# A change to a kernel

A Trainium2 kernel in raw Bass. Each change is traced through the code before it is run; then its result is given, and at the end why.

## The inputs

From the reference program:

~~~python
D_MODEL = 1024
BATCH = 1
SEQ = 2048
DEPTH = 1
DEC_BATCH = 1
DEC_SEQ = 32
PAST_LEN = 128
CHUNK = 64
POOL_WIDTH = D_MODEL // 2
POOL_GROUPS = 4
POOL_GROUP_DIM = POOL_WIDTH // POOL_GROUPS
POOL_WINDOWS = (2, 4, 8, 16)
POOL_HIST = max(POOL_WINDOWS) - 1
GMLP_WIDTH = D_MODEL // 2
GMLP_HEADS = 4
GMLP_HEAD_DIM = GMLP_WIDTH // GMLP_HEADS
GMLP_CHUNK = 128
N_BRANCH = 2
IN_COLS = POOL_WIDTH + 2 * GMLP_WIDTH + N_BRANCH * D_MODEL
N_GROUPS = 4
EXPERTS_PER_GROUP = 4
N_EXPERTS = N_GROUPS * EXPERTS_PER_GROUP
TOP_K = 2
D_EXPERT = D_MODEL // 2
DISPATCH_BLOCK = 256
EPS = 1e-6
kernel_name = "hybrid_pool_gmlp_hmoe_stream_step"
_drawn_inputs = setup_inputs
def setup_inputs(seed: int = 0) -> dict:
    key = jax.random.key(seed)
    ks = jax.random.split(key, 24)
    f32 = jnp.float32
    nrm = lambda k, s, sc: jax.random.normal(k, s, f32) * sc
    return {
        "x_prompt": nrm(ks[0], (BATCH, SEQ, D_MODEL), 1.0),
        "x_sample": nrm(ks[1], (DEC_BATCH, DEC_SEQ, D_MODEL), 1.0),
        "state_pool": nrm(ks[2], (DEPTH, DEC_BATCH, POOL_HIST, POOL_WIDTH), 0.5),
        "g_mix": 1.0 + nrm(ks[3], (DEPTH, D_MODEL), 0.02),
        "w_in": nrm(ks[4], (DEPTH, D_MODEL, IN_COLS), D_MODEL ** -0.5),
        "w_pool": nrm(ks[5], (DEPTH, POOL_GROUPS, POOL_GROUP_DIM, POOL_GROUP_DIM), POOL_GROUP_DIM ** -0.5),
        "pool_scale": 1.0 + nrm(ks[6], (DEPTH, POOL_WIDTH), 0.1),
        "g_v": 1.0 + nrm(ks[7], (DEPTH, GMLP_WIDTH), 0.02),
        "w_spatial": nrm(ks[8], (DEPTH, GMLP_HEADS, GMLP_CHUNK, GMLP_CHUNK), GMLP_CHUNK ** -0.5),
        "b_spatial": 1.0 + nrm(ks[9], (DEPTH, GMLP_HEADS, GMLP_CHUNK), 0.1),
        "w_up_pool": nrm(ks[10], (DEPTH, POOL_WIDTH, D_MODEL), POOL_WIDTH ** -0.5),
        "w_up_gmlp": nrm(ks[11], (DEPTH, GMLP_WIDTH, D_MODEL), GMLP_WIDTH ** -0.5),
        "w_out": nrm(ks[12], (DEPTH, D_MODEL, D_MODEL), D_MODEL ** -0.5),
        "g_ffn": 1.0 + nrm(ks[13], (DEPTH, D_MODEL), 0.02),
        "w_group": nrm(ks[14], (DEPTH, D_MODEL, N_GROUPS), D_MODEL ** -0.5),
        "b_group": nrm(ks[15], (DEPTH, N_GROUPS), 0.01),
        "w_router": nrm(ks[16], (DEPTH, D_MODEL, N_EXPERTS), D_MODEL ** -0.5),
        "b_router": nrm(ks[17], (DEPTH, N_EXPERTS), 0.01),
        "w_gate": nrm(ks[18], (DEPTH, N_EXPERTS, D_MODEL, D_EXPERT), D_MODEL ** -0.5),
        "w_up": nrm(ks[19], (DEPTH, N_EXPERTS, D_MODEL, D_EXPERT), D_MODEL ** -0.5),
        "w_down": nrm(ks[20], (DEPTH, N_EXPERTS, D_EXPERT, D_MODEL), D_EXPERT ** -0.5),
        "g_final": 1.0 + nrm(ks[21], (D_MODEL,), 0.02),
    }
def setup_inputs(seed=0):
    import zlib
    import numpy as np
    out = dict(_drawn_inputs(seed))
    spreads = {}
    factors = {'g_v': 2.829, 'g_ffn': 2.739, 'b_group': 8.0, 'b_router': 6.377, 'g_final': 2.745}
    for name, (base, spread) in spreads.items():
        noise = np.random.default_rng([zlib.crc32(name.encode()), seed]).standard_normal(out[name].shape)
        drawn = base * np.exp(spread * noise) if base else spread * noise
        out[name] = __import__('jax').numpy.asarray(drawn.astype(out[name].dtype))
    for name, factor in factors.items():
        out[name] = (out[name] * factor).astype(out[name].dtype)
    return out
~~~

## The kernel

This version passes the check below. Parts that the changes do not touch are left out, as marked.

~~~python
from contextlib import ExitStack
import concourse.bass as bass
from concourse import mybir
F32 = mybir.dt.float32
F32R = mybir.dt.float32r
BF16 = mybir.dt.bfloat16
I32 = mybir.dt.int32
U32 = mybir.dt.uint32
ALU = mybir.AluOpType
ACT = mybir.ActivationFunctionType
AX = mybir.AxisListType.X
P = 128
D = 1024
KD = D // P
SEQ = 2048
SAMPLE = 32
HALF = 512
# ... lines 18 to 20 left out
GROUP = 512
TPG = GROUP // P
NPROMPT = SEQ // GROUP
NT = SEQ // P + 1
NG, EPG = 4, 4
NE = NG * EPG
BPE = (SEQ + SAMPLE + P - 1) // P
NSLOT = NE * BPE
MAXBLK = (2 * (SEQ + SAMPLE)) // P + NE + 1
# ... lines 30 to 34 left out
def products(nc, out, pairs):
    n = len(pairs)
    last = None
    for i, ((lh, ll), (rh, rl)) in enumerate(pairs):
        nc.tensor.matmul(out, lh, rh, start=(i == 0), stop=False)
        nc.tensor.matmul(out, lh, rl, start=False, stop=False)
        last = nc.tensor.matmul(out, ll, rh, start=False, stop=(i == n - 1))
    return last
def bank_uses(nt, nt_next, first):
    seq = []
    if not first:
        seq += [("u", m) for m in range(4)]
        for i in range(4):
            seq += [("ga", 2 * i), ("ga", 2 * i + 1), ("gb", 2 * i), ("gb", 2 * i + 1)]
            seq += [("P", 2 * i), ("Q", 2 * i), ("P", 2 * i + 1), ("Q", 2 * i + 1)]
    seq += [("x", t, c) for t in range(nt_next) for c in range(2)]
# ... lines 51 to 59 stand in the diff
LAST_P_USES, N_LAST_P = bank_uses(TPG, 1, False)
SAM_USES, N_SAM = bank_uses(1, 0, False)
assert N_PRO % 2 == N_MID % 2 == 0
N_USES = N_PRO + (NPROMPT - 1) * N_MID + N_LAST_P + N_SAM
def wait_apart(eng, s, value, passed):
    eng.wait_ge(s, value)
    eng.sem_inc(passed, 1)
class PhaseOne:
    def __init__(self, g):
        self.g = g
        static = isinstance(g, int)
        self.pro = static and g < 0
        self.nt = 0 if self.pro else (1 if static and g == NPROMPT else TPG)
        self.n = SAMPLE if static and g == NPROMPT else GROUP
        self.rows = SAMPLE if static and g == NPROMPT else P
        self.next = not (static and g == NPROMPT)
        self.nt2 = 0 if not self.next else (1 if static and g == NPROMPT - 1 else TPG)
        self.n2 = SAMPLE if static and g == NPROMPT - 1 else GROUP
        self.rows2 = SAMPLE if static and g == NPROMPT - 1 else P
        before_last = N_PRO + (NPROMPT - 1) * N_MID
        if self.pro:
# ... lines 81 to 87 left out
        self.before = None if self.pro else (
            (LAST_P_USES, N_LAST_P) if static and g == NPROMPT else (MID_USES, N_MID))
    @property
    def prev(self):
# ... lines 92 to 105 left out
def build(nc, x_prompt, x_sample, state_pool, g_mix, w_in, w_pool, pool_scale, g_v, w_spatial, b_spatial,
# ... lines 107 to 109 left out
    def sem(name):
        return outer.enter_context(nc.semaphore(name))
    def tiles(stack):
        def sb(name, shape, dt=F32):
            return stack.enter_context(nc.sbuf_tensor(name, shape, dt))
        return sb
    h_dram = nc.dram_tensor("h_rows", [SEQ + SAMPLE + P, D], F32).ap()
    hn_dram = nc.dram_tensor("hn_rows", [SEQ + SAMPLE + P, D], F32).ap()
    slot_dram = nc.dram_tensor("slot_table", [P * NSLOT, 2], I32).ap()
    with outer:
# ... lines 120 to 124 left out
        psum = [outer.enter_context(nc.psum_tensor(f"bank{b}", [P, 512], F32)) for b in range(8)]
# ... lines 126 to 129 left out
def phase_one(nc, v):
    sem, psum, ident, running, iota16 = (v[k] for k in ("sem", "psum", "ident", "running", "iota16"))
    x_prompt, x_sample = v["x_prompt"], v["x_sample"]
    w_in, w_out = v["w_in"], v["w_out"]
    h_dram, hn_dram, slot_dram = v["h_dram"], v["hn_dram"], v["slot_dram"]
    bankA = [psum[5], psum[6]]
    bankR, bankC = psum[4], psum[7]
    bankV = psum[0:4]
    stack = ExitStack()
    with stack:
        sb = v["tiles"](stack)
        xT = [sb("xT_hi", [P, KD, GROUP], F32R), sb("xT_lo", [P, KD, GROUP], F32R)]
        mg = [sb("mg_hi", [P, KD, GROUP], F32R), sb("mg_lo", [P, KD, GROUP], F32R)]
        with ExitStack() as shared:
            s1 = v["tiles"](shared)
            pa = [s1("pa_hi", [P, KH, GROUP], F32R), s1("pa_lo", [P, KH, GROUP], F32R)]
            pb = [s1("pb_hi", [P, KH, GROUP], F32R), s1("pb_lo", [P, KH, GROUP], F32R)]
        h = sb("h", [P, TPG, D])
        hn = sb("hn", [P, 2, D])
        hnT = sb("hnT", [P, KD, P])
        sb("shared_tail", [P, 4 * KH * GROUP - TPG * D - 2 * D - KD * P])
# ... lines 151 to 157 stand in the diff
        ext = sb("ext", [P, GROUP + 16])
        win = [sb("win0", [P, GROUP + 16]), sb("win1", [P, GROUP + 16])]
        dd = [m[:, 0:2, :] for m in mg]
        junk = sb("junk", [P, D], BF16)
        hist = [sb("hist_prompt", [P, 4, 16]), sb("hist_sample", [P, 4, 16])]
        state = vf[0:16, :]
        corr = sb("corr", [P, 4, 16])
        wp_raw = win[0][:, 0:HALF].rearrange("p (g d) -> p g d", g=4)
        wsp_raw = win[1][:, 0:HALF].rearrange("p (g d) -> p g d", g=4)
        wp = [sb("wp_hi", [P, 4, P], F32R), sb("wp_lo", [P, 4, P], F32R)]
        ws = [sb("ws_hi", [P, 4, P], F32R), sb("ws_lo", [P, 4, P], F32R)]
        bsp = sb("bsp", [P, 4, P])
        gv = sb("gv", [P, HALF])
        gmix = sb("gmix", [P, D])
        gffn = sb("gffn", [P, D])
# ... lines 173 to 178 left out
        ss = sb("ss", [P, 12])
        ms = sb("ms", [P, 12])
        rs = sb("rs", [P, 12])
# ... lines 182 to 193 left out
        exps = sb("exps", [P, TPG, NG + 1])
        parts = sb("parts", [P, 2, TPG])
        pay = sb("pay", [P, 2, TPG, 2], I32)
        dest_f = sb("dest_f", [P, 2, TPG])
        dest = sb("dest", [P, 2, TPG], I32)
# ... lines 199 to 205 stand in the diff
            "const_in", "const_tr", "const_ok", "setup", "dve_setup"))
        passed_pool, passed_dve = sem("passed_pool"), sem("passed_dve")
        raw_in = [sem("raw_in0"), sem("raw_in1")]
# ... lines 209 to 215 stand in the diff
        d_ok, d_hi, d_lo, pa_hi = sem("d_ok"), sem("d_hi"), sem("d_lo"), sem("pa_hi")
        pb_hi, pb_ok = sem("pb_hi"), sem("pb_ok")
        mix_ok, mg_hi, mg_ok = sem("mix_ok"), sem("mg_hi"), sem("mg_ok")
        res_in, o_full, h_part, h_ss, h_ms, h_rs, hn_ok, h_out = (sem(s) for s in (
            "res_in", "o_full", "h_part", "h_ss", "h_ms", "h_rs", "hn_ok", "h_out"))
        hn_out = [sem("hn_out0"), sem("hn_out1")]
        exps_in, exps_ok, spare_out = sem("exps_in"), sem("exps_ok"), sem("spare_out")
        lg_full, lg_ok, mask_ok, cum_full, dest_ok, scattered = (sem(s) for s in (
            "lg_full", "lg_ok", "mask_ok", "cum_full", "dest_ok", "scattered"))
        hist_full, hist_ok, hist_out = sem("hist_full"), sem("hist_ok"), sem("hist_out")
        def win_view(c0, k0, nk, width):
            return w_in[0, k0 * P:(k0 + nk) * P, c0:c0 + width].rearrange("(k p) n -> p k n", p=P)
        def panel_sources(i, pro):
            whole = lambda r: r[:, :, :]
            wide = lambda r: r[:, :, :].rearrange("p (k a) n -> p k (a n)", a=2)
            if pro:
                i += NPAN - PRE
            if i < 2:
                return [(whole, win_view(HALF + i * 256, 0, 8, 256))]
            if i < 14:
                j, kind = (i - 2) // 3, (i - 2) % 3
                if kind < 2:
                    return [(whole, win_view(3 * HALF + kind * D + j * 256, 0, 8, 256))]
# ... lines 239 to 250 left out
        def x_rows(ph, t, nxt=True):
            g = ph.g + 1 if nxt else ph.g
            if isinstance(g, int) and g == NPROMPT:
                return x_sample[0, :, :]
            return x_prompt[0, bass.ds(g * GROUP + t * P, P), :]
# ... lines 256 to 265 left out
        def full(eng, ph, *key):
            b, q = ph.use(*key)
            eng.wait_ge(a_full[b], q + 1)
            return b
        def freed(eng, ph, *key):
            b, q = ph.use(*key)
            eng.wait_ge(a_free[b], q + 1)
        def panel_done(eng, ph, i):
# ... lines 274 to 287 left out
            elif i == 19:
                eng.wait_ge(v_full, (ph.g + 1) * TPG + ph.nt2)
# ... lines 290 to 292 left out
            eng.wait_ge(a_full[b], q + 1)
# ... lines 294 to 296 left out
        def _(sp):
# ... lines 298 to 312 left out
            sp.wait_ge(setup, 1)
            sp.dma_start(state[1:16, :], v["state_pool"][0, 0, :, :]).then_inc(const_in, 16)
            with nc.allow_non_contiguous_dma(reason="short columns of constants"):
                for dst, src in consts:
                    sp.dma_start(dst, src).then_inc(const_in, 16)
            def load_panel(ph, i):
                par, n = ph.panel(i)
                if not (ph.pro and i < 2):
                    sp.wait_ge(w_lo, n - 1)
                for view, src in panel_sources(i, ph.pro):
                    sp.dma_start(view(raw[par]), src).then_inc(raw_in[par], 16)
            def store_h(ph, tiles):
                for t in tiles:
                    sp.wait_ge(hn_ok, ph.g * TPG + t + 1)
                    rows = bass.ds(ph.g * GROUP + t * P, ph.rows)
                    sp.dma_start(h_dram[rows, :], h[0:ph.rows, t, :]).then_inc(h_out, 16)
                    sp.dma_start(hn_dram[rows, :], hn[0:ph.rows, t % 2, :]).then_inc(hn_out[t % 2], 16)
            def body(ph):
                count = PRE if ph.pro else (NPAN if ph.next else NPAN - PRE)
                for i in range(count):
                    load_panel(ph, i)
                    if not ph.pro and i == 15:
                        panel_done(sp, ph, 13)
                        for t in range(ph.nt):
                            sp.dma_start(h[0:ph.rows, t, :], x_rows(ph, t, False)).then_inc(res_in, 16)
# ... lines 338 to 343 left out
                if isinstance(ph.g, int) and ph.g == NPROMPT - 1:
                    sp.wait_ge(vf_ok, NT)
                    sp.dma_start(v["new_v"][0, 0, :, :], vf[0:SAMPLE, :]).then_inc(v_out, 16)
            passes(sp, body)
            sp.wait_ge(v_out, 16)
            sp.wait_ge(h_out, 16 * NT)
            sp.wait_ge(hn_out[0], 16 + 16 * (2 * NPROMPT + 1))
            sp.wait_ge(hn_out[1], 16 + 16 * 2 * NPROMPT)
            for c, out in ((0, v["new_pool_prompt"]), (1, v["new_pool_sample"])):
                sp.wait_ge(hist_ok, c + 1)
                sp.dma_start(out[0, 0, :, :], histT[1:16, c, :]).then_inc(hist_out, 16)
            sp.wait_ge(hist_out, 32)
        @block.gpsimd
        def _(pool):
# ... lines 358 to 379 left out
            for rows in (h_dram, hn_dram):
                pool.dma_start(rows[SEQ + SAMPLE:SEQ + SAMPLE + P, :], zero_rows).then_inc(spare_out, 16)
            def rsqrt(ms_sem, value, rows, col, done):
                pool.wait_ge(ms_sem, value)
                nc.gpsimd.tensor_tensor(rs[0:rows, col:col + 1], ms[0:rows, col:col + 1], half_neg[0:rows, :],
                                        ALU.pow).then_inc(done, 1)
            def scatter(ph):
                pool.wait_ge(dest_ok, ph.g + 1)
                wait_apart(pool, scattered, 16 + 32 * TPG * ph.g, passed_pool)
                for t in range(ph.nt):
                    for c in range(2):
                        nc.gpsimd.indirect_dma_start(
                            out=slot_dram,
                            out_offset=bass.IndirectOffsetOnAxis(ap=dest[0:ph.rows, c, t:t + 1], axis=0),
# ... lines 394 to 411 stand in the diff
                    rsqrt(v_ms, first + t + 1, ph.rows2, 4 + t, v_rs)
                if not ph.next:
                    scatter(ph)
            passes(pool, body)
            pool.wait_ge(scattered, 16 + 32 * NT)
        @block.scalar
        def _(act):
# ... lines 419 to 424 left out
            def split(ph, i):
                par, n = ph.panel(i)
                loads = sum(len(panel_sources(q, ph.pro)) for q in range(par, i + 1, 2))
                act.wait_ge(raw_in[par], 16 * (loads if ph.pro else 2 + 13 * ph.g + loads))
                if not (ph.pro and i < 2):
                    panel_done(act, ph, i - 2)
                for q in range(4):
                    nc.scalar.activation(part(wh[par], q), part(raw[par], q), ACT.Copy).then_inc(w_hi, 1)
            def softmaxes(ph):
# ... lines 434 to 445 stand in the diff
                        for m in (2 * i, 2 * i + 1):
                            freed(act, ph, "u", m)
                            if m == 0:
                                act.wait_ge(hn_out[0], 32 * g + 16)
                                act.wait_ge(hn_out[1], 32 * g + 16)
                            nc.scalar.activation(pb[0][:, m, 0:n], win[m % 2][:, 0:n], ACT.Copy).then_inc(pb_hi, 1)
                    for i in range(4):
                        for kind, name in enumerate(("ga", "gb")):
                            split(ph, 3 + 3 * i + kind)
                            for c in range(2):
                                b = full(act, ph, name, 2 * i + c)
                                if kind == 0 and c == 0:
                                    if i:
                                        act.wait_ge(mg_ok, g * 8 + 2 * i)
                                    else:
# ... lines 461 to 466 stand in the diff
                            nc.scalar.activation(mg[0][:, m, 0:n], win[m % 2][:, 0:n], ACT.Copy).then_inc(mg_hi, 1)
                        if ph.prev and i == 1:
                            softmaxes(ph.prev)
# ... lines 470 to 478 stand in the diff
                                             bankA[b][:, :].rearrange("p (k i) -> p k i", k=4)[:, :, 0:r],
                                             ACT.Copy).then_inc(xT_hi, 1)
                    if t == min(1, ph.nt2 - 1):
                        split(ph, 1 if ph.pro else 16)
                if not ph.pro:
                    if not ph.next:
                        split(ph, 16)
                    split(ph, 17)
                    if ph.next:
                        split(ph, 18)
                    for t in range(ph.nt):
# ... lines 490 to 492 left out
                        nc.scalar.activation(junk[0:ph.rows, :], h[0:ph.rows, t, :], ACT.Square,
                                             accum_out=ss[0:ph.rows, 8 + t:9 + t]).then_inc(h_ss, 1)
                    if ph.next:
                        split(ph, 19)
                if ph.next:
                    split(ph, o + 2)
                for t in range(max(ph.nt, ph.nt2)):
                    r = ph.rows2
                    if t < ph.nt2:
                        act.wait_ge(v_full, first + t + 1)
                        nc.scalar.activation(junk[0:r, 0:HALF], bankV[t][0:r, :], ACT.Square,
                                             accum_out=ss[0:r, 4 + t:5 + t]).then_inc(v_ss, 1)
                    if t < ph.nt:
                        if t:
                            act.wait_ge(lg_full, TPG * g + t)
                        for c in range(2):
                            b = full(act, ph, "hn", t, c)
                            nc.scalar.activation(hnT[:, 4 * c:4 * c + 4, 0:ph.rows],
                                                 bankA[b][:, :].rearrange("p (k i) -> p k i", k=4)[:, :, 0:ph.rows],
                                                 ACT.Copy).then_inc(a_free[b], 1)
                    if t < ph.nt2:
                        act.wait_ge(vf_ok, first + t + 1)
# ... lines 515 to 519 left out
                def d_high(m):
# ... lines 521 to 523 left out
                    nc.scalar.activation(dd[0][:, m % 2, 0:n2], win[(m + 1) % 2][:, 0:n2], ACT.Copy).then_inc(d_hi, 1)
# ... lines 525 to 541 left out
        def _(dve):
            tt, ts, stt = nc.vector.tensor_tensor, nc.vector.tensor_scalar, nc.vector.scalar_tensor_tensor
            lo = lambda out, x, hi: tt(out, x, hi.bitcast(F32), ALU.subtract)
            dve.wait_ge(setup, 12)
            for m in range(4):
                ts(corr[:, m, :], iota16[:, :], 1.0, float(2 << m), ALU.add, ALU.min)
# ... lines 548 to 551 left out
            for m in range(4):
                ts(corr[:, m, :], corr[:, m, :], float(2 << m), None, ALU.mult)
# ... lines 554 to 560 left out
            nc.vector.tensor_copy(hist[1][:, :, :], bankA[0][:, 0:64].rearrange("p (g i) -> p g i", g=4))\
                .then_inc(dve_setup, 1)
            def split(ph, i):
                par, n = ph.panel(i)
                for q in range(4):
                    dve.wait_ge(w_hi, 4 * n + q + 1)
                    last = lo(part(wl[par], q), part(raw[par], q), part(wh[par], q))
                last.then_inc(w_lo, 1)
            def mean(ss_sem, value, rows, col, width, done):
# ... lines 570 to 581 stand in the diff
                    lo(xT[1][:, 4 * c:4 * c + 4, t * P:t * P + r],
                       bankA[b][:, :].rearrange("p (k i) -> p k i", k=4)[:, :, 0:r],
                       xT[0][:, 4 * c:4 * c + 4, t * P:t * P + r]).then_inc(a_free[b], 1)
            def add_residual(ph, half):
                r = ph.rows
                for t in range(ph.nt):
                    dve.wait_ge(res_in, 16 * (ph.g * TPG + ph.nt))
                    dve.wait_ge(o_full, ph.g * 2 * TPG + half * ph.nt + t + 1)
                    part = h[0:r, t, half * HALF:(half + 1) * HALF]
                    tt(part, bankV[t][0:r, :], part, ALU.add).then_inc(h_part, 1)
            def norm_h(ph, t):
                r, num = ph.rows, ph.g * TPG + t
                mean(h_ss, num + 1, r, 8 + t, D, h_ms)
                dve.wait_ge(h_rs, num + 1)
                if t >= 2:
                    dve.wait_ge(hn_out[t % 2], 16 + 32 * ph.g + 16)
                    full(dve, ph, "hn", t - 2, 1)
                stt(hn[0:r, t % 2, :], h[0:r, t, :], rs[0:r, 8 + t:9 + t], gffn[0:r, :], ALU.mult, ALU.mult)\
                    .then_inc(hn_ok, 1)
            def norm_v(ph, t):
                r, num = ph.rows2, (ph.g + 1) * TPG + t
                mean(v_ss, num + 1, r, 4 + t, HALF, v_ms)
                dve.wait_ge(v_rs, num + 1)
                stt(vf[0:r, :], bankV[t][0:r, :], rs[0:r, 4 + t:5 + t], gv[0:r, :], ALU.mult, ALU.mult)\
                    .then_inc(vf_ok, 1)
                dve.wait_ge(vn_hi, num + 1)
                lo(vn[1][0:r, t, :], vf[0:r, :], vn[0][0:r, t, :]).then_inc(vn_ok, 1)
            def logits(ph, t):
# ... lines 610 to 612 left out
                tt(lg[0:r, t, 8:24], bankR[0:r, 4:20], br[0:r, 4:20], ALU.add).then_inc(lg_ok, 1)
            def take_a(ph, m):
# ... lines 615 to 617 left out
                nc.vector.tensor_copy(ext[:, 16:16 + ph.n2], bankA[b][:, 0:ph.n2]).then_inc(a_free[b], 1)
            def pooled(ph, m):
                hs, n2 = (hist[1] if ph.n2 == SAMPLE else hist[0]), ph.n2
                end, src = n2 + 16, ext
                for level in range(m + 1):
                    s, dst = 1 << level, win[level % 2]
                    dve.drain()
                    tt(dst[:, 2 * s:end], src[:, 2 * s:end], src[:, s:end - s], ALU.add)
                    src = dst
                nc.vector.tensor_copy(hs[:, m, :], ext[:, n2:end])
                dve.drain()
                if ph.pro:
                    tt(src[:, 16:32], src[:, 16:32], corr[:, m, :], ALU.mult)
                    dve.drain()
                d = win[(m + 1) % 2][:, 0:n2]
                stt(d, src[:, 16:end], 1.0 / (2 << m), ext[:, 16:end], ALU.mult, ALU.subtract).then_inc(d_ok, 1)
                dve.wait_ge(d_hi, (ph.g + 1) * 4 + m + 1)
                lo(dd[1][:, m % 2, 0:n2], d, dd[0][:, m % 2, 0:n2]).then_inc(d_lo, 1)
            def pa_low(ph, m):
                b = full(dve, ph, "pm", m)
                dve.wait_ge(pa_hi, (ph.g + 1) * 4 + m + 1)
                stt(pa[1][:, m, 0:ph.n2], bankA[b][:, 0:ph.n2], pscale[:, m:m + 1], pa[0][:, m, 0:ph.n2].bitcast(F32),
# ... lines 640 to 648 stand in the diff
                for t in ts_:
                    nc.vector.max(best[0:r, t, :], lg[0:r, t, 0:8])
                dve.drain()
                for t in ts_:
                    nc.vector.max_index(besti[0:r, t, :], best[0:r, t, :], lg[0:r, t, 0:8])
# ... lines 654 to 656 left out
                tt(exps[0:r, 0:ph.nt, 0:NG], lg[0:r, 0:ph.nt, 0:NG],
# ... lines 658 to 662 left out
                ts(pen[0:r, :, :], inside[0:r, :, :], -NEG, NEG, ALU.mult, ALU.add)
                for t in ts_:
                    wide = inside[0:r, t, :].unsqueeze(2).broadcast_to([r, NG, EPG])
                    tt(el[0:r, t, :].rearrange("p (a b) -> p a b", a=NG),
                       lg[0:r, t, 8:24].rearrange("p (a b) -> p a b", a=NG), wide, ALU.mult)
# ... lines 668 to 688 left out
                tt(msum[0:r, 0:nt, :], mask[0:r, 0, 0:nt, :], mask[0:r, 1, 0:nt, :], ALU.add).then_inc(mask_ok, 1)
            def place(ph):
# ... lines 691 to 707 left out
                ts(parts[0:r, 1, 0:nt], second, 1.0, None, ALU.add)
# ... lines 709 to 712 left out
                tt(parts[0:r, 0, 0:nt], parts[0:r, 0, 0:nt], parts[0:r, 1, 0:nt], ALU.mult)
                dve.drain()
                stt(dest_f[0:r, :, 0:nt], low7[0:r, :, 0:nt], float(NSLOT), high7[0:r, :, 0:nt], ALU.mult, ALU.add)
# ... lines 716 to 718 left out
                which = slice(g * TPG, g * TPG + nt) if isinstance(g, int) else bass.ds(g * TPG, TPG)
# ... lines 720 to 723 left out
                tt(weight[:, 1, :], parts[0:r, 0, 0:nt], second, ALU.mult)
                for c in range(2):
                    last = stt(dest[0:r, c, 0:nt], rec[0:r, 0:nt, c], float(BPE), dest_f[0:r, c, 0:nt],
                               ALU.mult, ALU.add)
                last.then_inc(dest_ok, 1)
            def body(ph):
                g, n = ph.g, ph.n
# ... lines 731 to 736 stand in the diff
                        for m in (2 * i, 2 * i + 1):
                            b = full(dve, ph, "u", m)
                            t1 = win[m % 2][:, 0:n]
                            tt(t1, bankA[b][:, 0:n], S[:, m, 0:n], ALU.mult).then_inc(a_free[b], 1)
                            dve.wait_ge(pb_hi, g * 4 + m + 1)
# ... lines 742 to 753 stand in the diff
                                freed(dve, ph, gate, m)
                                b = full(dve, ph, name, m)
                                part = S[:, 2 * kind + c, 0:n]
                                tt(part, bankA[b][:, 0:n], part, ALU.mult).then_inc(a_free[b], 1)
                            dve.drain()
                            t1 = win[m % 2][:, 0:n]
                            tt(t1, S[:, c, 0:n], S[:, 2 + c, 0:n], ALU.add).then_inc(mix_ok, 1)
                            dve.wait_ge(mg_hi, g * 8 + m + 1)
                            lo(mg[1][:, m, 0:n], t1, mg[0][:, m, 0:n]).then_inc(mg_ok, 1)
                    split(ph, 15)
                for t in range(ph.nt2):
                    rows_of_x(ph, t)
                    if t == min(1, ph.nt2 - 1):
                        split(ph, 1 if ph.pro else 16)
                if not ph.pro:
                    if not ph.next:
                        split(ph, 16)
                    add_residual(ph, 0)
                    split(ph, 17)
                    if ph.next:
                        split(ph, 18)
# ... lines 775 to 779 left out
                if ph.next:
                    split(ph, o + 2)
                for t in range(max(ph.nt, ph.nt2)):
                    if t < ph.nt2:
                        norm_v(ph, t)
                    if t < ph.nt and (t < ph.nt - 1 or not ph.next):
                        logits(ph, t)
                if not ph.next:
# ... lines 788 to 790 left out
                split(ph, o + 3)
# ... lines 792 to 797 left out
                split(PhaseOne(g + 1), 0)
                take_a(ph, 2)
                pooled(ph, 2)
                pa_low(ph, 0)
# ... lines 802 to 810 stand in the diff
                dve.wait_ge(hist_full, c + 1)
                nc.vector.tensor_copy(histT[:, c, :], (bankA[0], bankA[1])[c][0:16, :]).then_inc(hist_ok, 1)
        @block.tensor
        def _(pe):
            pe.wait_ge(setup, 12)
            pe.wait_ge(const_in, 16 * 12)
            for m in range(4):
                nc.tensor.transpose(bankA[0][:, 16 * m:16 * m + 16], state[:, m * P:(m + 1) * P], ident[0:16, 0:16])
            for hd in range(4):
                last = nc.tensor.transpose(bankC[:, hd * P:(hd + 1) * P], wsp_raw[:, hd, :], ident[:, :])
            last.then_inc(const_tr, 1)
            pe.wait_ge(dve_setup, 1)
            def take(ph, *key):
                b, q = ph.use(*key)
                wait(pe, a_free[b], q)
                return b
            def rows_of_x(ph, t):
                r, num = ph.rows2, (ph.g + 1) * TPG + t
                pe.wait_ge(x_scaled, num + 1)
                for c in range(2):
# ... lines 831 to 837 stand in the diff
                par, n = ph.panel(i)
                pe.wait_ge(w_lo, n + 1)
                return wh[par], wl[par]
            def chunk(ph, i, c, name, m, src, ks, n):
                wh_, wl_ = start_panel(ph, i)
                b = take(ph, name, m)
                cols = slice(c * P, (c + 1) * P)
                return products(nc, bankA[b][:, 0:n],
                                [((wh_[:, kw, cols], wl_[:, kw, cols]), (src[0][:, ka, 0:n], src[1][:, ka, 0:n]))
                                 for kw, ka in ks]).then_inc(a_full[b], 1)
            def token_major(ph, i, t, src, k0, rows, n_acc):
# ... lines 849 to 852 left out
                for k in range(4):
                    ah, al = src[0][:, k0 + k, cols], src[1][:, k0 + k, cols]
                    wh4, wl4 = view(wh_)[:, k, :], view(wl_)[:, k, :]
                    out = bankV[t][0:rows, :]
# ... lines 857 to 860 left out
            def transpose_hn(ph, t):
                r = ph.rows
                pe.wait_ge(hn_ok, ph.g * TPG + t + 1)
                for c in range(2):
# ... lines 865 to 869 left out
                    last.then_inc(a_full[b], 1)
# ... lines 871 to 886 left out
            def pool_products(ph, m):
                pe.wait_ge(d_lo, (ph.g + 1) * 4 + m + 1)
                b = take(ph, "pm", m)
                products(nc, bankA[b][:, 0:ph.n2],
                         [((wp[0][:, m, :], wp[1][:, m, :]), (dd[0][:, m % 2, 0:ph.n2], dd[1][:, m % 2, 0:ph.n2]))])\
                    .then_inc(a_full[b], 1)
# ... lines 893 to 905 stand in the diff
                every = [(k, k) for k in range(KD)]
                if not ph.pro:
                    for i in range(2):
                        for c in range(2):
                            chunk(ph, i, c, "u", 2 * i + c, xT, every, n)
                    for i in range(4):
                        for kind, name in enumerate(("ga", "gb")):
                            for c in range(2):
                                chunk(ph, 2 + 3 * i + kind, c, name, 2 * i + c, xT, every, n)
                        pe.wait_ge(pb_ok, g * 4 + 4)
                        for c in range(2):
                            chunk(ph, 4 + 3 * i, c, "P", 2 * i + c, pa, [(k, k) for k in range(4)], n)
# ... lines 918 to 928 stand in the diff
                        if t < ph.nt:
                            token_major(ph, 15, t, mg, 4, ph.rows, 1).then_inc(o_full, 1)
                    for t in range(ph.nt):
                        pe.wait_ge(h_part, g * 2 * TPG + t + 1)
# ... lines 933 to 936 left out
                else:
                    for t in range(ph.nt2):
                        rows_of_x(ph, t)
                if ph.next:
                    freed(pe, ph, "x", ph.nt2 - 1, 0)
                    freed(pe, ph, "x", ph.nt2 - 1, 1)
                    for t in range(ph.nt2):
                        if not ph.pro:
                            pe.wait_ge(h_part, g * 2 * TPG + TPG + t + 1)
                        last = token_major(ph, o, t, xT, 0, ph.rows2, 0)
                    last.then_inc(half_used, 1)
                for t in range(max(ph.nt, ph.nt2)):
                    if t < ph.nt2:
                        token_major(ph, o + 1, t, xT, 4, ph.rows2, 1).then_inc(v_full, 1)
# ... lines 951 to 954 left out
                if not ph.next:
# ... lines 956 to 958 left out
                chunk(ph, o + 2, 0, "a", 0, xT, every, n2)
                if ph.nt:
                    router(ph, ph.nt - 1)
                chunk(ph, o + 2, 1, "a", 1, xT, every, n2)
                chunk(ph, o + 3, 0, "a", 2, xT, every, n2)
                pool_products(ph, 0)
                chunk(ph, o + 3, 1, "a", 3, xT, every, n2)
# ... lines 966 to 972 stand in the diff
                pe.wait_ge(a_free[c], (N_USES + 1 - c) // 2)
                for m in range(4):
                    last = nc.tensor.transpose((bankA[0], bankA[1])[c][0:16, m * P:(m + 1) * P], hist[c][:, m, :],
                                               ident[:, :])
                last.then_inc(hist_full, 1)
        block_stack.close()
def phase_three(nc, v):
    sem, psum, ident, running, iota16 = (v[k] for k in ("sem", "psum", "ident", "running", "iota16"))
# ... lines 981 to 984 left out
    with stack:
        sb = v["tiles"](stack)
        raw_gu = sb("raw_gu", [P, 2 * KD, HALF])
        raw_d = sb("raw_d", [P, KH, D])
        gu = [sb("gu_hi", [P, 2 * KD, HALF], F32R), sb("gu_lo", [P, 2 * KD, HALF], F32R)]
        dn = [sb("dn_hi", [P, KH, D], F32R), sb("dn_lo", [P, KH, D], F32R)]
        x = sb("x_rows", [P, D])
        xT = [sb("ex_hi", [P, KD, P], F32R), sb("ex_lo", [P, KD, P], F32R)]
        sg = sb("sg", [P, HALF])
        hid = sb("hid", [P, HALF])
# ... lines 995 to 1005 left out
        passed_pool = sem("passed_pool3")
        tab_ok = sem("tab_ok")
        gate_in, up_in, down_in = sem("gate_in"), sem("up_in"), sem("down_in")
        spare_ok = sem("spare_ok")
        moved = sem("moved")
        e_hi, e_lo = sem("e_hi"), sem("e_lo")
        idx_ok, x_rows_in = sem("idx_ok"), sem("x_rows_in")
        x_tr = sem("x_tr")
        ex_hi, ex_lo = sem("ex_hi"), sem("ex_lo")
        g_done, u1_done, sg_ok, hid_ok = (sem(n) for n in ("g_done", "u1_done", "sg_ok", "hid_ok"))
        gu_done = sem("gu_done")
        th_done, hT_hi = sem("th_done"), sem("hT_hi")
        hT_lo = sem("hT_lo")
        y_done = sem("y_done")
        y_read = sem("y_read")
        y_out = sem("y_out")
# ... lines 1022 to 1030 left out
        with nc.Block() as block:
            @block.sync
            def _(sp):
                def load(e, first):
                    which = slice(0, 1) if first else bass.ds(e, 1)
                    view = lambda w: w[0, which, :, :].rearrange("a (k p) f -> p (a k) f", p=P)
                    if not first:
                        sp.wait_ge(e_lo, SPLITS * e + (KD - SPLITS))
                    sp.dma_start(raw_gu[:, 0:KD, :], view(v["w_gate"])).then_inc(gate_in, 16)
                    if not first:
                        sp.wait_ge(e_lo, SPLITS * e + (2 * KD - SPLITS))
                    sp.dma_start(raw_gu[:, KD:2 * KD, :], view(v["w_up"])).then_inc(up_in, 16)
                    if not first:
                        sp.wait_ge(e_lo, SPLITS * e)
                    sp.dma_start(raw_d[:, :, :], view(v["w_down"])).then_inc(down_in, 16)
# ... lines 1046 to 1049 left out
            def _(pool):
                pool.dma_start(slots[:, :, :], slot_dram.rearrange("(p n) o -> p n o", p=P)).then_inc(y_out, 16)
                nc.gpsimd.memset(spare[:, :], 0.0).then_inc(spare_ok, 1)
                for c in range(2):
                    nc.gpsimd.memset(y[:, c * HALF:(c + 1) * HALF], 0.0).then_inc(y_read, 1)
# ... lines 1055 to 1092 left out
            def _(act):
# ... lines 1094 to 1110 left out
                def split(e, lo):
                    use_sigmoid_table(1)
                    act.wait_ge(gu_done, lo + 1)
                    act.wait_ge(gate_in, 16 * e + 16)
                    for k in range(2 * KD):
                        if k == KD:
                            act.wait_ge(up_in, 16 * e + 16)
                        if k == KD + 4:
                            weigh(lo)
                        nc.scalar.activation(gu[0][:, k, :], raw_gu[:, k, :], ACT.Copy).then_inc(e_hi, 1)
# ... lines 1121 to 1147 left out
            def _(dve):
                tt, ts, stt = nc.vector.tensor_tensor, nc.vector.tensor_scalar, nc.vector.scalar_tensor_tensor
# ... lines 1150 to 1160 left out
                src = blk_f
                for n, step in enumerate((1, 2, 4, 8)):
# ... lines 1163 to 1166 left out
                    src = dst
# ... lines 1168 to 1179 left out
                def split(e, lo):
                    for k in range(2 * KD):
                        dve.wait_ge(e_hi, SPLITS * e + k + 1)
                        lo_half(gu[1][:, k, :], raw_gu[:, k, :], gu[0][:, k, :]).then_inc(e_lo, 1)
# ... lines 1184 to 1186 left out
                def per_block(e, lo, j, first=False):
# ... lines 1188 to 1195 left out
                    tt(hid[:, 0:256], bankU[0][:, 0:256], sg[:, 0:256], ALU.mult).then_inc(hid_ok, 1)
# ... lines 1197 to 1200 left out
                    tt(hid[:, 256:512], bankU[1][:, 0:256], sg[:, 256:512], ALU.mult).then_inc(hid_ok, 1)
# ... lines 1202 to 1260 left out
def phase_four(nc, v):
    sem, h_dram = v["sem"], v["h_dram"]
# ... lines 1263 to 1265 left out
    with stack:
        sb = v["tiles"](stack)
# ... lines 1268 to 1271 left out
        ss = sb("ss4", [P, NT])
        ms = sb("ms4", [P, NT])
        rs = sb("rs4", [P, NT])
        half_neg = sb("half_neg4", [P, 1])
        gf_in, ss_ok, ms_ok, root_ok, out_ok, half_ok = (
            sem(n) for n in ("gf_in", "ss_ok", "ms_ok", "root_ok", "out_ok", "half_ok"))
        h_in = [sem(f"h_in{i}") for i in range((NT + 1) // 2)]
        stored = sem("stored")
# ... lines 1280 to 1282 left out
        with nc.Block() as block:
# ... lines 1284 to 1301 left out
            def store(act, n):
                i, first, r, t = tiles_of[n]
# ... lines 1304 to 1307 left out
            def _(act):
                for n, (i, first, r, t) in enumerate(tiles_of):
# ... lines 1310 to 1312 left out
                    nc.scalar.activation(sq[0:r, n % 2, :], rows[i][0:r, t, :], ACT.Square,
                                         accum_out=ss[0:r, n:n + 1]).then_inc(ss_ok, 1)
# ... lines 1315 to 1320 left out
            def _(dve):
                def scale(n):
                    i, first, r, t = tiles_of[n]
                    dve.wait_ge(root_ok, n + 1)
                    nc.vector.scalar_tensor_tensor(out[0:r, n, :], rows[i][0:r, t, :], rs[0:r, n:n + 1],
                                                   gf[0:r, :], ALU.mult, ALU.mult).then_inc(out_ok, 1)
# ... lines 1327 to 1353 left out
~~~

## The check

Each version is built for the chip and then run in the instruction-level simulator with its race detector on. The run must end, and the outputs must be finite and agree with the reference within bounds. A version can fail by a data race, a semaphore race, a deadlock, NaN or inf, wrong values, a read of memory that it has not written, or a refusal by the build. The simulator fills memory that was never written with NaN and refuses most reads of bytes that still belong to an earlier tile.

## Change 1, to the kernel above

~~~diff
--- before.py
+++ after.py
@@ -51,9 +51,7 @@
     if not first:
         seq += [("hn", t, c) for t in range(nt) for c in range(2)]
     if nt_next:
-        seq += [("a", 0), ("a", 1), ("a", 2), ("pm", 0), ("a", 3), ("pm", 1)]
-        seq += [("sp", t) for t in range(nt_next)]
-        seq += [("pm", 2), ("pm", 3)]
+        seq += [("a", 0), ("a", 1), ("a", 2), ("pm", 0), ("a", 3), ("pm", 1), ("pm", 2), ("pm", 3)]
     return {key: i for i, key in enumerate(seq)}, len(seq)
 PRO_USES, N_PRO = bank_uses(0, TPG, True)
 MID_USES, N_MID = bank_uses(TPG, TPG, False)
@@ -151,7 +149,7 @@
         raw = [sb("raw0", [P, 8, 256]), sb("raw1", [P, 8, 256])]
         wh = [sb("wh0", [P, 8, 256], F32R), sb("wh1", [P, 8, 256], F32R)]
         wl = [sb("wl0", [P, 8, 256], F32R), sb("wl1", [P, 8, 256], F32R)]
-        xb = sb("xb", [P, 2, D])
+        xb = sb("xb", [P, TPG, D])
         S = sb("S", [P, 4, GROUP])
         vf = sb("vf", [P, HALF])
         vn = [m[:, 4:8, :] for m in mg]
@@ -199,7 +197,7 @@
         tok_all = sb("tok_all", [P, NT], I32)
         empty = S[:, 2:4, :].rearrange("p a n -> p (a n)")[:, 0:2 * NSLOT].rearrange("p (n o) -> p n o", o=2).bitcast(I32)
         zero_rows = S[:, 0:2, :].rearrange("p a n -> p (a n)")
-        histT = xb[0:16, :, 0:HALF]
+        histT = xb[0:16, 0:2, 0:HALF]
         low7 = sb("low7", [P, 2, TPG], I32)
         high7 = sb("high7", [P, 2, TPG], I32)
         const_in, const_tr, const_ok, setup, dve_setup = (sem(s) for s in (
@@ -209,7 +207,8 @@
         w_hi, w_lo, half_used = sem("w_hi"), sem("w_lo"), sem("half_used")
         a_full = [sem("a0_full"), sem("a1_full")]
         a_free = [sem("a0_free"), sem("a1_free")]
-        x_in = [sem("x_in0"), sem("x_in1")]
+        x_in = sem("x_in")
+        sp_full, sp_read = sem("sp_full"), sem("sp_read")
         x_ss, x_ms, x_rs, x_scaled, xT_hi = (sem(s) for s in ("x_ss", "x_ms", "x_rs", "x_scaled", "xT_hi"))
         v_full, v_ss, v_ms, v_rs, vf_ok, vn_hi, vn_ok, v_out = (sem(s) for s in (
             "v_full", "v_ss", "v_ms", "v_rs", "vf_ok", "vn_hi", "vn_ok", "v_out"))
@@ -394,18 +393,18 @@
                             in_=pay[0:ph.rows, c, t, :], in_offset=None).then_inc(scattered, 16)
             def body(ph):
                 first = (ph.g + 1) * TPG
-                if ph.prev and not ph.next:
+                if ph.nt2:
+                    if not ph.pro:
+                        pool.wait_ge(xT_hi, 2 * first)
+                    if ph.n2 == GROUP:
+                        src = x_prompt[0, bass.ds((ph.g + 1) * GROUP, GROUP), :].rearrange("(t p) d -> p t d", p=P)
+                        pool.dma_start(xb[:, :, :], src).then_inc(x_in, 16)
+                    else:
+                        pool.dma_start(xb[0:SAMPLE, 0, :], x_sample[0, :, :]).then_inc(x_in, 16)
+                if ph.prev:
                     scatter(ph.prev)
                 for t in range(ph.nt2):
-                    if t >= 2 or not ph.pro:
-                        pool.wait_ge(xT_hi, 2 * (first + t - 1))
-                    pool.dma_start(xb[0:ph.rows2, t % 2, :], x_rows(ph, t)).then_inc(x_in[t % 2], 16)
-                    if ph.prev and t == min(1, ph.nt2 - 1):
-                        scatter(ph.prev)
-                    if t:
-                        rsqrt(x_ms, first + t, ph.rows2, (t - 1) % 2, x_rs)
-                if ph.nt2:
-                    rsqrt(x_ms, first + ph.nt2, ph.rows2, (ph.nt2 - 1) % 2, x_rs)
+                    rsqrt(x_ms, first + t + 1, ph.rows2, t, x_rs)
                 for t in range(ph.nt):
                     rsqrt(h_ms, ph.g * TPG + t + 1, ph.rows, 8 + t, h_rs)
                 for t in range(ph.nt2):
@@ -434,12 +433,22 @@
                 act.wait_ge(exps_in, ph.g + 1)
                 nc.scalar.activation(exps[0:ph.rows, 0:ph.nt, :], exps[0:ph.rows, 0:ph.nt, :], ACT.Exp)\
                     .then_inc(exps_ok, 1)
+            def squares_of_x(ph):
+                if ph.nt2:
+                    act.wait_ge(x_in, 16 * (ph.g + 2))
+                for t in range(ph.nt2):
+                    r, num = ph.rows2, (ph.g + 1) * TPG + t
+                    if t:
+                        act.wait_ge(x_ss, num)
+                    nc.scalar.activation(junk[0:r, :], xb[0:r, t, :], ACT.Square,
+                                         accum_out=ss[0:r, t:t + 1]).then_inc(x_ss, 1)
             def body(ph):
                 n, n2, g = ph.n, ph.n2, ph.g
                 first = (g + 1) * TPG
                 o = 0 if ph.pro else 18
                 if ph.pro:
                     split(ph, 0)
+                    squares_of_x(ph)
                 else:
                     for i in range(2):
                         split(ph, i + 1)
@@ -461,6 +470,8 @@
                                         act.wait_ge(pb_ok, g * 4 + 4)
                                 nc.scalar.activation(S[:, 2 * kind + c, 0:n], bankA[b][:, 0:n], ACT.Sigmoid)\
                                     .then_inc(a_free[b], 1)
+                            if i == 3 and kind == 0:
+                                squares_of_x(ph)
                         split(ph, 5 + 3 * i)
                         for m in (2 * i, 2 * i + 1):
                             act.wait_ge(mix_ok, g * 8 + m + 1)
@@ -470,9 +481,6 @@
                     split(ph, 15)
                 for t in range(ph.nt2):
                     r = ph.rows2
-                    act.wait_ge(x_in[t % 2], 16 * ((g + 1) * (TPG // 2) + t // 2 + 1))
-                    nc.scalar.activation(junk[0:r, :], xb[0:r, t % 2, :], ACT.Square,
-                                         accum_out=ss[0:r, t % 2:t % 2 + 1]).then_inc(x_ss, 1)
                     for c in range(2):
                         b = full(act, ph, "x", t, c)
                         nc.scalar.activation(xT[0][:, 4 * c:4 * c + 4, t * P:t * P + r],
@@ -570,12 +578,16 @@
                 dve.wait_ge(ss_sem, value)
                 ts(ms[0:rows, col:col + 1], ss[0:rows, col:col + 1], 1.0 / width, EPS, ALU.mult, ALU.add)\
                     .then_inc(done, 1)
+            def norm_x(ph):
+                r, first = ph.rows2, (ph.g + 1) * TPG
+                for t in range(ph.nt2):
+                    mean(x_ss, first + t + 1, r, t, D, x_ms)
+                for t in range(ph.nt2):
+                    dve.wait_ge(x_rs, first + t + 1)
+                    stt(xb[0:r, t, :], xb[0:r, t, :], rs[0:r, t:t + 1], gmix[0:r, :], ALU.mult, ALU.mult)\
+                        .then_inc(x_scaled, 1)
             def rows_of_x(ph, t):
                 r, num = ph.rows2, (ph.g + 1) * TPG + t
-                mean(x_ss, num + 1, r, t % 2, D, x_ms)
-                dve.wait_ge(x_rs, num + 1)
-                stt(xb[0:r, t % 2, :], xb[0:r, t % 2, :], rs[0:r, t % 2:t % 2 + 1], gmix[0:r, :], ALU.mult, ALU.mult)\
-                    .then_inc(x_scaled, 1)
                 for c in range(2):
                     b = full(dve, ph, "x", t, c)
                     dve.wait_ge(xT_hi, 2 * num + c + 1)
@@ -640,9 +652,9 @@
                     ALU.mult, ALU.subtract).then_inc(a_free[b], 1)
             def spatial(ph, t):
                 r = ph.rows2
-                b = full(dve, ph, "sp", t)
-                tt(S[:, :, t * P:t * P + r], bankA[b][:, :].rearrange("p (h i) -> p h i", h=4)[:, :, 0:r],
-                   bsp[:, :, 0:r], ALU.add).then_inc(a_free[b], 1)
+                dve.wait_ge(sp_full, (ph.g + 1) * TPG + t + 1)
+                tt(S[:, :, t * P:t * P + r], bankV[t][:, :].rearrange("p (h i) -> p h i", h=4)[:, :, 0:r],
+                   bsp[:, :, 0:r], ALU.add).then_inc(sp_read, 1)
             def choose(ph):
                 r, ts_ = ph.rows, range(ph.nt)
                 dve.drain()
@@ -731,6 +743,7 @@
                 o = 0 if ph.pro else 18
                 if ph.pro:
                     split(ph, 0)
+                    norm_x(ph)
                 else:
                     for i in range(2):
                         split(ph, i + 1)
@@ -742,12 +755,14 @@
                             lo(pb[1][:, m, 0:n], t1, pb[0][:, m, 0:n]).then_inc(pb_ok, 1)
                     for i in range(4):
                         split(ph, 3 + 3 * i)
-                        split(ph, 4 + 3 * i)
-                        split(ph, 5 + 3 * i)
                         if ph.prev and i == 1:
                             choose(ph.prev)
                         if ph.prev and i == 2:
                             place(ph.prev)
+                        if i == 3:
+                            norm_x(ph)
+                        split(ph, 4 + 3 * i)
+                        split(ph, 5 + 3 * i)
                         for c in range(2):
                             m = 2 * i + c
                             for kind, (gate, name) in enumerate((("ga", "P"), ("gb", "Q"))):
@@ -802,9 +817,9 @@
                 take_a(ph, 3)
                 pooled(ph, 3)
                 pa_low(ph, 1)
+                pa_low(ph, 2)
                 for t in range(ph.nt2):
                     spatial(ph, t)
-                pa_low(ph, 2)
                 pa_low(ph, 3)
             passes(dve, body)
             for c in range(2):
@@ -831,7 +846,7 @@
                     b = take(ph, "x", t, c)
                     for k in range(4):
                         last = nc.tensor.transpose(bankA[b][:, k * P:k * P + r],
-                                                   xb[0:r, t % 2, (4 * c + k) * P:(4 * c + k + 1) * P],
+                                                   xb[0:r, t, (4 * c + k) * P:(4 * c + k + 1) * P],
                                                    ident[0:r, 0:r])
                     last.then_inc(a_full[b], 1)
             def start_panel(ph, i):
@@ -893,13 +908,12 @@
             def spatial(ph, t):
                 r = ph.rows2
                 pe.wait_ge(vn_ok, (ph.g + 1) * TPG + t + 1)
-                b = take(ph, "sp", t)
                 for hd in range(4):
                     cols = slice(hd * P, (hd + 1) * P)
-                    last = products(nc, bankA[b][:, hd * P:hd * P + r],
+                    last = products(nc, bankV[t][:, hd * P:hd * P + r],
                                     [((vn[0][0:r, t, cols], vn[1][0:r, t, cols]),
                                       (ws[0][0:r, hd, 0:r], ws[1][0:r, hd, 0:r]))])
-                last.then_inc(a_full[b], 1)
+                last.then_inc(sp_full, 1)
             def body(ph):
                 g, n, n2 = ph.g, ph.n, ph.n2
                 o = 0 if ph.pro else 18
@@ -918,11 +932,12 @@
                             chunk(ph, 4 + 3 * i, c, "Q", 2 * i + c, pb, [(4 + k, k) for k in range(4)], n)
                         if ph.prev and i == 1:
                             count(ph.prev)
-                    pe.wait_ge(mg_ok, g * 8 + 8)
-                    pe.wait_ge(vn_ok, g * TPG + ph.nt)
+                    pe.wait_ge(mg_ok, g * 8 + 4)
+                    pe.wait_ge(sp_read, g * TPG + ph.nt)
                     for t in range(ph.nt):
                         last = token_major(ph, 14, t, mg, 0, ph.rows, 0)
                     last.then_inc(half_used, 1)
+                    pe.wait_ge(mg_ok, g * 8 + 8)
                     for t in range(max(ph.nt, ph.nt2)):
                         if t < ph.nt2:
                             rows_of_x(ph, t)
@@ -966,7 +981,8 @@
                 pool_products(ph, 1)
                 for t in range(ph.nt2):
                     spatial(ph, t)
-                pool_products(ph, 2)
+                    if t == min(1, ph.nt2 - 1):
+                        pool_products(ph, 2)
                 pool_products(ph, 3)
             passes(pe, body)
             for c in range(2):
~~~

### Trace

1. Inventory, in the diff's order.
- `bank_uses`: the four `("sp", t)` entries leave the rotation of `psum[5]`/`psum[6]`.
- `xb` grows from `[P, 2, D]` to `[P, TPG, D]`; `histT` becomes `xb[0:16, 0:2, 0:HALF]`.
- Semaphores: `x_in` becomes one semaphore; `sp_full` and `sp_read` are new.
- Pool: one DMA for all x tiles, then `scatter(ph.prev)`, then the rsqrts on columns 0 to 3.
- ACT: `squares_of_x` fills `ss` columns 0 to 3 in group i == 3 (after `split(ph, 0)` in the prologue); the old squares leave the x loop.
- DVE: `norm_x` is added; `choose`, `place` and `norm_x` precede `split(4+3i)` and `split(5+3i)`; `spatial` reads `bankV[t]`; `pa_low(2)` moves ahead of it.
- PE: x transposes index `xb` by `t`; `spatial` writes `bankV[t]`; `pool_products(2)` follows spatial tile 1; panel 14 waits for `mg_ok` +4 and `sp_read`, with `mg_ok` +8 after it.

2. Does the rotation still agree? N_PRO = 8 + 8 = 16. N_MID = 4 + 32 + 8 + 8 + 8 = 60. N_LAST_P = 4 + 32 + 2 + 8 + 8 = 54. N_SAM = 4 + 32 + 2 = 38. The assertion on even counts holds. The tail runs a0, a1, a2, pm0, a3, pm1, pm2, pm3, and PE issues those keys in that order. On alternating banks pm2 follows a3 and pm3 follows pm1. `take_a(ph, 3)` and `pa_low(ph, 1)` come before the DVE waits for pm2 and pm3, so the frees arrive. The final wait uses the new N_USES, which is even. The body of `use` is left out; only its key table changed.

3. Is there space? `xb` adds 8 KiB per partition. The printed large tiles in KiB: xT 32, mg 32, shared 32, raw/wh/wl 48, xb 16, S 8, vf 2, ext and win about 6.2, junk 2, hist and corr 0.75, wp and ws 8, bsp 2, gv 2, gmix and gffn 8, about 199 in all. The Trainium skill (SBUF) gives about 208 usable. The remaining tiles that show a size are tens to hundreds of bytes, but lines 173 to 178 and 182 to 193 are left out, so the exact total cannot be formed. About 9 KiB remains for them.

4. Can the x DMA overwrite live rows? Pool waits `xT_hi` >= `2 * first`. At g = 0 that is 8, and the prologue supplies 4 tiles × 2. At g = 3 it is 32, from four sets of 8. ACT increments `xT_hi` only after `full(act, ph, "x", t, c)`, thus after the PE transposes have read `xb`, and those followed `x_scaled`. At g = -1 nothing has used `xb` yet. The source `(t p) d -> p t d` puts row t·128+p at `xb[p, t]`, as the tiled loads did, and its partitions stay in dim 0. At g = 3 only `xb[0:SAMPLE, 0, :]` is loaded, and `rows2` = 32 with nt2 = 1 reads exactly that.

5. Can `x_in` be met by mixed increments? There is one DMA per pass; ACT waits 16 at g = -1, 32 at g = 0, 80 at g = 3. The next DMA is issued after `xT_hi`, which ACT raises after its own `x_in` wait. Only one DMA is in flight on the semaphore, so the shared-count hazard of the Trainium skill (DMA) is absent.

6. Statistics. ACT writes `ss[t]`; DVE waits `x_ss` first+t+1 and writes `ms[t]`; pool waits `x_ms` of the same value and writes `rs[t]`; DVE waits `x_rs` before `stt`. Columns 0..3 are clear of v's 4..7 and h's 8..11. Reuse of `ss[t]` next pass: ACT has passed `full` on the x transposes, which needed `x_scaled`, which needed the DVE mean. The `junk` overwrites on ACT are spaced by `x_ss` waits, and the last v square precedes a `vf_ok` wait.

7. Does the early `norm_x` deadlock? At i == 3, DVE has done `split(12)` and waits `x_ss`. ACT must finish `split(12)` and the `ga` sigmoids of m = 6, 7. Those chunks use panel 11, whose DVE split is `5+3*2`, done at i == 2. The `S` guard, `mg_ok` g*8+6, was met at the end of i == 2. ACT then waits only for `x_in`, whose DMA precedes `scatter`. Pool's rsqrts come after `scatter(ph.prev)`, which needs `dest_ok` from `place` at i == 2, before `norm_x`. No cycle.

8. Do `choose` and `place` suffer from standing before two splits? `choose` at i == 1 works on `lg`; its hand-off to ACT is followed by softmaxes after i == 1's mixes, which do not gate `choose` in the printed lines. `place` at i == 2 needs the PE `count`, issued after the P and Q chunks of panel 7. Panel 7 was split at i == 1, and its banks were freed by DVE at i == 1. The softmaxes need i == 1's `mix_ok`, besides `choose`'s hand-off. Neither needs panels 10 or 11. Some lines of both functions are left out.

9. Is `bankV[t]` free when spatial writes it? PE waits `vn_ok` (g+1)*4+t+1. In `norm_v` that increment follows the `stt` reading `bankV[t]`, which follows `v_ms`, itself after the ACT square's `v_ss`. Both readers are finished. Each head's product group ends before the next starts, so clearing the bank's written bits harms no open group. DVE then reads only columns 0:r of each head, all written.

10. Next overwrite of `bankV`: panel 14 waits `sp_read` g*4+nt. At g = 0 it needs 4 and the prologue gives 4. At g = 3 it needs 16, given 16. At the sample pass it needs 17, given 16+1. Removing the `vn_ok` wait loses nothing, since `sp_read` follows `sp_full`, which follows `vn_ok`. PE writes `bankV[t+1]` while DVE reads `bankV[t]`: different banks.

11. Is `mg_ok` +4 enough for panel 14? `token_major(ph, 14, t, mg, 0, ...)` reads mg k = 0..3, and `mg_ok` rises once per m in order. Panel 15 reads k = 4..7 and now stands behind +8. `half_used` rising earlier still follows the last read of panel 14's weights. `vn` lies in mg 4..7: ACT overwrites it after `mix_ok`, issued by DVE after its `sp_full` waits, so PE's reads are complete.

12. Tail order: `pa_low(2)` waits pm2, which PE issues after spatial 0 and 1. Those need `vn_ok`, raised by the earlier `norm_v` calls, not by DVE's own spatial. pm2 needs d_lo for m = 2, given by `pooled(ph, 2)`. In `pooled(3)` DVE waits `d_hi`; dd slot 1 was last read by pm1, issued before any spatial. With nt2 = 1, `min(1, 0)` = 0, so pm2 is still issued once. The ACT lines for d and pa are left out; their keys stay in the same relative order.

13. `histT`: written after `hist_full`, after the passes, when `xb` is no longer loaded; the last transposes of `xb` were ordered in pass 3. The view has the old shape.

14. Weighing. No missing order, lost count or cycle is found. The riskiest new access is PE's spatial write into `bankV[t]` and its overwrite by panel 14, closed by `pe.wait_ge(vn_ok, ...)` and `pe.wait_ge(sp_read, g * TPG + ph.nt)`. What uncertainty remains is the partly unseen space total and the left-out ACT lines. The forecast is that the version passes.

Verdict before the run: it passes the check (chance of passing: 87 in 100).

### Result

The version failed with a data race.

~~~text
RaceCondition: Single-core race (core 0)
READ(S) without proper synchronization with prior op WRITE(S) which is DVE instruction #99, but this READ is only synchronized with DVE instructions through #98.
Prior Instruction I-2137 : DVE TensorTensor wait:S[sp_full]>=1 out=[dt.float32@S_set:[[2048, 128], [512, 4], [1, 128]]] in=[dt.float32@bank0_set:[[512, 128], [1, 512]], dt.float32@bsp_set:[[512, 128], [1, 512]]] op=AluOpType.add  update:S[sp_read]++1
Current Instruction I-2156 : DVE TensorTensor wait:S[a0_full]>=9 out=[dt.float32@win0_set:[[528, 128], [1, 512]]] in=[dt.float32@bank5_set:[[512, 128], [1, 512]], dt.float32@S_set:[[2048, 128], [1, 512]]] op=AluOpType.mult  update:S[a0_free]++1
~~~

## Trying a fix

The message names two DVE instructions: I-2137, the first `spatial` add (`sp_full` >= 1), DVE instruction #99, writes S; I-2156, the first "u" product, reads S after `a0_full` >= 9 and is ordered only behind DVE #98. The prologue has 16 uses, eight per bank, so that ninth fill needs `a0_free` at 8, whose last increment is `pa_low(ph, 2)`, now standing just before `spatial`. Before the change `spatial` itself raised `a_free`, so the rotation ordered its writes. `sp_read` reaches PE only at panel 14, after the read. All four tiles write columns of `S[:, 0, :]`. A repair must complete them on DVE before the product. A drain after the loop serves every pass and keeps `pa_low(ph, 2)` early; ACT's later writes to S follow `pb_ok`.

~~~diff
--- before.py
+++ after.py
@@ -821,4 +821,5 @@
                 for t in range(ph.nt2):
                     spatial(ph, t)
+                dve.drain()
                 pa_low(ph, 3)
             passes(dve, body)
~~~

The drain finishes every `spatial` write to S before `pa_low(ph, 3)` and thus before the next pass reads S, as the drain between the S products and their sum already does. No count, bank or tile changes. It waits only for DVE work already issued, so it adds no cycle. A second fault hidden behind the first message, above all in the left-out lines of `choose` and `place`, is the remaining risk; a pass is likely. Chance of passing: 84 in 100.

The patched version passed the check.

The run confirms that `dve.drain()` after the `spatial` loop removes the reported race and that the check finds no second fault behind it; the patched version was not run on a chip. The drain is a real ordering and cures the fault. It gives up any overlap of the last `spatial` with `pa_low(ph, 3)`, and keeps every part of the change. No other printed place needs mending.

## Why change 1 failed

The check's rule, from the message and the patched run: a DVE read of bytes that an earlier DVE instruction wrote needs a wait or a `dve.drain()` covering that write; queue order is not enough. In the passing kernel pm2 was use 18 of the prologue, counted from 0, and `pa_low(ph, 2)` came after the spatials, so its `a_free` covered them.

On the chip, the Trainium skill (VectorE) measured stale same-engine reads between consecutive operations and says one intervening DVE operation removed them. Here `pa_low(ph, 3)` and one panel split, `split(ph, 1)`, intervene, so likely only the checker objects; this was not run.

The trace in hindsight. Step 10 is true in what it says of `bankV`, but it stopped short. It treated `sp_read` only as PE's guard for `bankV` and never asked who waits for the other side of `spatial`, its write of `S`. No step followed `S` from `spatial` to `tt(t1, bankA[b][:, 0:n], S[:, m, 0:n], ALU.mult)`; DVE's own order was taken as enough by silence.

Step 12 examined the move of `pa_low(ph, 2)` ahead of the spatials only for deadlock. Step 2 had the counts; carrying them one use further, to the first `u` fill and the free it waits for, would have shown the gap. The printed `full`, `take` and tail order suffice for that once `use`, whose body is left out, is taken to alternate the two banks, as the final wait for `(N_USES + 1 - c) // 2` implies.

Step 14's claim that no order was missing was therefore false. The sums in steps 2, 3, 5 and 10 recount correctly, and the run of the patched version showed no second fault.

To carry over. When a change gives an instruction its own semaphore or moves the increment that used to follow it, list every later reader of its output, same engine included, and recompute which write that reader's remaining wait chain reaches.
